# A change to a kernel

A Trainium2 kernel in raw Bass. Each change is traced through the code before it is run; then its result is given, and at the end why.

## The inputs

From the reference program:

~~~python
D_MODEL = 2048
BATCH = 1
SEQ = 128
DEPTH = 1
DEC_BATCH = 1
DEC_SEQ = 512
PAST_LEN = 256
GRID_W = 64
N_HEADS = 16
Q_LORA = 512
KV_LORA = 256
D_NOPE = 128
D_ROPE = 64
D_V = 128
ROPE_FREQS = D_ROPE // 4
ROPE_BASE = 10000.0
Q_BLOCK = 128
GM_WIDTH = 2048
GM_GROUPS = 8
GM_GC = GM_WIDTH // GM_GROUPS
CHUNK = 128
N_EXPERTS = 16
D_FF_EXPERT = D_MODEL // 2
EC_FACTOR = 2
IN_SPLITS = (Q_LORA, KV_LORA, D_ROPE, GM_WIDTH, GM_WIDTH, D_MODEL, D_MODEL)
IN_WIDTH = sum(IN_SPLITS)
EPS = 1e-6
kernel_name = "hybrid_mla_gmlp_ec_diffusion_step"
_drawn_inputs = setup_inputs
def setup_inputs(seed: int = 0) -> dict:
    key = jax.random.key(seed)
    ks = jax.random.split(key, 32)
    f = jnp.float32
    nrm = lambda k, shape, s: jax.random.normal(k, shape, f) * s
    L, D, H = DEPTH, D_MODEL, N_HEADS
    return {
        'x_prompt': nrm(ks[0], (BATCH, SEQ, D), 1.0),
        'x_sample': nrm(ks[1], (DEC_BATCH, DEC_SEQ, D), 1.0),
        'c': nrm(ks[2], (DEC_BATCH, D), 1.0),
        'cache_ckv': nrm(ks[3], (DEC_BATCH, L, PAST_LEN, KV_LORA), 1.0),
        'cache_krope': nrm(ks[4], (DEC_BATCH, L, PAST_LEN, D_ROPE), 1.0),
        'c_ctx': nrm(ks[5], (D,), 1.0),
        'g_attn': 1.0 + nrm(ks[6], (L, D), 0.02),
        'g_ffn': 1.0 + nrm(ks[7], (L, D), 0.02),
        'w_ada': nrm(ks[8], (L, D, 6 * D), 0.5 * D ** -0.5),
        'b_ada': nrm(ks[9], (L, 6 * D), 0.02),
        'w_in': nrm(ks[10], (L, D, IN_WIDTH), D ** -0.5),
        'g_qa': 1.0 + nrm(ks[11], (L, Q_LORA), 0.02),
        'w_qb': nrm(ks[12], (L, Q_LORA, H * (D_NOPE + D_ROPE)), Q_LORA ** -0.5),
        'g_kv': 1.0 + nrm(ks[13], (L, KV_LORA), 0.02),
        'w_uk': nrm(ks[14], (L, KV_LORA, H, D_NOPE), KV_LORA ** -0.5),
        'w_uv': nrm(ks[15], (L, KV_LORA, H, D_V), KV_LORA ** -0.5),
        'w_o_mla': nrm(ks[16], (L, H * D_V, D), (H * D_V) ** -0.5),
        'g_sgu': 1.0 + nrm(ks[17], (L, GM_WIDTH), 0.02),
        'w_s': nrm(ks[18], (L, GM_GROUPS, CHUNK, CHUNK), CHUNK ** -0.5),
        'b_s': 1.0 + nrm(ks[19], (L, GM_GROUPS, CHUNK), 0.02),
        'w_o_gm': nrm(ks[20], (L, GM_WIDTH, D), GM_WIDTH ** -0.5),
        'w_out': nrm(ks[21], (L, D, D), D ** -0.5),
        'w_router': nrm(ks[22], (L, D, N_EXPERTS), D ** -0.5),
        'w_e1': nrm(ks[23], (L, N_EXPERTS, D, D_FF_EXPERT), D ** -0.5),
        'w_e3': nrm(ks[24], (L, N_EXPERTS, D, D_FF_EXPERT), D ** -0.5),
        'w_e2': nrm(ks[25], (L, N_EXPERTS, D_FF_EXPERT, D), D_FF_EXPERT ** -0.5),
        'g_final': 1.0 + nrm(ks[26], (D,), 0.02),
    }
def setup_inputs(seed=0):
    import zlib
    import numpy as np
    out = dict(_drawn_inputs(seed))
    spreads = {}
    factors = {'cache_ckv': 8.0,
     'cache_krope': 8.0,
     'g_attn': 2.893,
     'g_ffn': 8.0,
     'g_qa': 8.0,
     'w_qb': 2.703,
     'g_kv': 2.708,
     'w_uk': 3.105,
     'g_sgu': 8.0,
     'b_s': 8.0,
     'g_final': 2.896}
    for name, (base, spread) in spreads.items():
        noise = np.random.default_rng([zlib.crc32(name.encode()), seed]).standard_normal(out[name].shape)
        drawn = base * np.exp(spread * noise) if base else spread * noise
        out[name] = __import__('jax').numpy.asarray(drawn.astype(out[name].dtype))
    for name, factor in factors.items():
        out[name] = (out[name] * factor).astype(out[name].dtype)
    return out
~~~

## The kernel

This version passes the check below. Parts that the changes do not touch are left out, as marked.

~~~python
from contextlib import ExitStack
import numpy as np
import concourse.bass as bass
from concourse import mybir
ALU = mybir.AluOpType
ACT = mybir.ActivationFunctionType
AX = mybir.AxisListType
F32 = mybir.dt.float32
F32R = mybir.dt.float32r
U32 = mybir.dt.uint32
P = 128
D = 2048
KT = D // P
N_CTX, N_LAT = 128, 512
N_TOK = N_CTX + N_LAT
# ... lines 16 to 24 left out
EXPERTS, D_FF = 16, D // 2
CAP_LAT, CAP_CTX = 2 * N_LAT // EXPERTS, 2 * N_CTX // EXPERTS
SLOTS = CAP_LAT + CAP_CTX
NC = 512
KG = 4
# ... lines 30 to 33 left out
LAT_KEYS = N_KEY - N_CTX
# ... lines 35 to 46 left out
    def new(self, name, shape, dtype):
        size = 4 * int(np.prod(shape[1:]))
        t = self.nc.alloc_sbuf_tensor_at(name, list(shape), dtype, offset=self.at)
        self.at += (size + 31) // 32 * 32
        assert self.at <= SBUF_TO, (name, self.at)
        return t
# ... lines 53 to 55 left out
    def sem(name):
        made.append(nc.alloc_semaphore(name))
        return made[-1]
# ... lines 59 to 62 left out
def load_piece(sp, st, n, slot, dst, src):
    sp.wait_ge(st.split, n + 1)
    sp.dma_start(dst, src).then_inc(st.landed[slot], 16)
def piece_hi(act, st, n, slot, uses, dst, src):
    act.wait_ge(st.landed[slot], 16 * uses)
    act.wait_ge(st.used, n + 1)
    act.activation(dst, src, ACT.Copy).then_inc(st.hi, 1)
def piece_lo(dve, st, n, dst, src, hi):
    dve.wait_ge(st.hi, n + 1)
    dve.tensor_tensor(dst, src, hi.bitcast(F32), ALU.subtract).then_inc(st.split, 1)
# ... lines 73 to 99 left out
def phase_front(nc, M, I, W, O):
    m = Map(nc, M.phase_at)
    hT_at = m.at
    M.hT_hi = m.new("hT_hi", [P, KT, N_TOK], F32R)
    M.hT_lo = m.new("hT_lo", [P, KT, N_TOK], F32R)
    M.hT_end = m.at
# ... lines 106 to 115 left out
    M.qk_at = m.at
# ... lines 117 to 134 left out
    M.qaT_hi, M.qaT_lo = (m.new(f"qaT_{h}", [P, KG, N_TOK], F32R) for h in ("hi", "lo"))
    m.at = kr_at
    M.krT_hi, M.krT_lo = (m.new(f"krT_{h}", [P, N_KEY], F32R) for h in ("hi", "lo"))
# ... lines 138 to 154 left out
    c_st = M.c_st
# ... lines 156 to 159 left out
    M.hw_raw = Map(nc, W.at).new("hw_raw", [P, 2, HW_ALL], F32)
    part = Map(nc, W.at + 4 * 2 * HW_ALL)
    M.hw_hi, M.hw_lo = (part.new(f"hw_{h}", [P, 2, HW_K + HW_N + HW_R], F32R) for h in ("hi", "lo"))
    first = Map(nc, M.phase_at)
    M.ckvT = first.new("ckvT", [P, 2, N_KEY], F32)
    M.ckvT_hi, M.ckvT_lo = (first.new(f"ckvT_{h}", [P, 2, N_KEY], F32R) for h in ("hi", "lo"))
    M.hw_in, M.kv_full, M.kv_in = [M.pool_sem("hw_in0"), M.pool_sem("hw_in1")], M.pool_sem("kv_full_in"), M.pool_sem("kv_in")
# ... lines 167 to 169 left out
    W_CHUNK = {c: c - 2 + 4 if c < GU else c - 6 if c < GA else c - 2 for c in range(2, N_CH)}
# ... lines 171 to 174 left out
    with ExitStack() as ctx:
        sem = phase_semaphores(ctx, nc, M)
        ps = [ctx.enter_context(nc.psum_tensor(f"i_ps{b}", [P, NC], F32)) for b in range(8)]
# ... lines 178 to 196 left out
        M.front_stored = [(st_sem[t], 16 * n_stores(N_CH)) for t in range(TT)] + [(mod_out, 64 * BLOCKS)]
# ... lines 198 to 213 left out
        def _(sp):
# ... lines 215 to 222 left out
            def load_in(n):
# ... lines 224 to 226 left out
                src = I["w_in_q"][g] if c == 0 else I["w_in_kv"][g] if c == 1 else I["w_in"][W_CHUNK[c], g]
                sp.dma_start(draw[n % 2][:, 0:KG * WIDTH[c]], src).then_inc(d_in[n % 2], 16)
# ... lines 229 to 266 left out
        def _(pool):
            pool.memset(M.ident[:], 0.0).then_inc(ident0, 1)
            pool.wait_ge(ident0, 1)
            pool.affine_select(out=M.ident[:], in_=M.ident[:], compare_op=ALU.not_equal, fill=1.0, base=0,
# ... lines 271 to 302 left out
            for dst, src in ((g_q[:], I["g_qa"].to_broadcast((P, Q_LORA))), (g_kv[:], I["g_kv"].to_broadcast((P, KV_LORA))),
                             (table[:], I["rope_rows"].rearrange("(t p) n -> p t n", p=P))):
                pool.dma_start(dst, src).then_inc(consts, 16)
# ... lines 306 to 345 left out
            for dst, src in ((M.krT_hi, M.kvT_hi_d[:, 2, :]), (M.krT_lo, M.kvT_lo_d[:, 2, :])):
                pool.dma_start(dst[:], src).then_inc(back_in, 16)
            for dst, src in ((M.qaT_hi, M.qaT_hi_d), (M.qaT_lo, M.qaT_lo_d)):
                for t in range(TT):
                    pool.dma_start(dst[:, :, bass.ts(t, P)], src[t].rearrange("p (j n) -> p j n", j=KG)).then_inc(back_in, 16)
# ... lines 351 to 362 left out
        def _(act):
# ... lines 364 to 437 left out
            act.activation(c_st[:, :, 0:2], csil[:].rearrange("p s t -> p t s"), ACT.Copy).then_inc(c_ok, 1)
# ... lines 439 to 472 left out
            for n in range(2):
                w = slice(0, split_width(n))
# ... lines 475 to 478 left out
        def _(dve):
# ... lines 480 to 500 left out
            def modulate(g):
                dve.wait_ge(mod_ok, 2 * g + 2)
                for k in range(KG):
                    h, j = k % 2, k // 2
                    for r, (a, b) in enumerate(((0, N_CTX), (N_CTX, N_TOK))):
# ... lines 506 to 534 left out
            def squares(done, n, src, dst):
                if n:
                    dve.wait_ge(done, n)
                dve.scalar_tensor_tensor(junk[:, 0:src.shape[-1]], src, 1.0, src, ALU.mult, ALU.mult, accum_out=dst).then_inc(done, 1)
# ... lines 539 to 576 left out
            def k_turned():
                for t in range(KEYT):
                    b = t % 2
                    dve.wait_ge(k_hi, t + 1)
                    src = ps[6 + b][:, 0:3 * P] if t < TT else past[:, t - TT, :]
                    dve.tensor_tensor(stg[b][1][:, 0:3 * P], src, stg[b][0][:, 0:3 * P].bitcast(F32), ALU.subtract).then_inc(k_lo, 1)
# ... lines 583 to 601 left out
            def gm_mixed(i):
                for t in range(TT):
                    dve.wait_ge(g_mm, TT * i + t + 1)
                    dve.wait_ge(acc_free, TT * (GU + i) + t + 1)
                    for h in range(2):
                        c = slice(h * GC, (h + 1) * GC)
                        ins = dve.scalar_tensor_tensor(ev[:, t, c], ps[6 + (TT * i + t) % 2][:, c], b_col[:, 2 * i + h:2 * i + h + 1], ev[:, t, c], ALU.add, ALU.mult)
                    ins.then_inc(g_mix, 1)
            dve.memset(c_st[:], 0.0).then_inc(c_zero, 1)
# ... lines 611 to 647 left out
            for n in range(2):
                w = slice(0, split_width(n))
# ... lines 650 to 652 left out
        def _(pe):
            def turn(t):
                pe.wait_ge(x_hat, t + 1)
                for q in range(4):
                    if t:
                        pe.wait_ge(*((ev_act, 2 * (t - 1) + q + 1) if q < 2 else (ev_dve, 2 * (t - 1) + q - 1)))
                    for j in range(4):
                        ins = pe.transpose(ps[q][:, bass.ts(j, P)], x_row[t % 3][:, bass.ts(4 * q + j, P)], M.ident[:])
                    ins.then_inc(x_tr, 1)
            def ada(g, q):
# ... lines 663 to 666 left out
                for i in range(2):
                    k = 2 * q + i
                    for j in range(4):
                        c0 = i * 4 * 2 * P + j * 2 * P
                        ins = pe.matmul(ps[5 + g % 2][32 * j:32 * j + 32, 0:2 * P], c_st[:, k, :], W.stage[:, n % 4, c0:c0 + 2 * P],
                                        start=(k == 0), stop=(k == KT - 1), skip_group_check=True)
                ins.then_inc(a_used, 1)
            def columns(g):
# ... lines 675 to 677 left out
                for h in range(2):
                    ins = pe.transpose(ps[7][:, bass.ts(h, P)], mod_rows[:, bass.ts(h, P)], M.ident[:])
# ... lines 680 to 696 left out
            def sum_rows(b):
# ... lines 698 to 703 left out
                for r in range(2):
                    for j in range(4):
                        ins = pe.matmul(ps[5][32 * j:32 * j + 32, :], one[:, r, :], acc[r][:, bass.ts(j, NC)],
                                        start=(r == 0), stop=(r == 1), skip_group_check=True)
                ins.then_inc(b_sum, 1)
            def q_turn(t):
# ... lines 710 to 712 left out
                for j in range(KG):
                    ins = pe.transpose(ps[6 + t % 2][:, bass.ts(j, P)], ev[:, t, bass.ts(j, P)], M.ident[:])
                ins.then_inc(q_tr, 1)
            def k_turn(t):
# ... lines 717 to 722 left out
                for j in range(2):
                    pe.transpose(ps[6 + t % 2][:, bass.ts(j, P)], ev[:, t, bass.ts(j, P)], M.ident[:])
                pe.transpose(ps[6 + t % 2][:, 2 * P:3 * P], kr[:, t, :], M.ident[:]).then_inc(k_tr, 1)
# ... lines 726 to 738 left out
            def gm_turn(i, t):
# ... lines 740 to 743 left out
                for j in range(KG):
                    ins = pe.transpose(ps[6 + n % 2][:, bass.ts(j, P)], ev[:, t, bass.ts(j, P)], M.ident[:])
# ... lines 746 to 796 left out
def phase_heads(nc, M, I, W):
# ... lines 798 to 801 left out
    prob_c = m.new("prob_ctx", [P, N_CTX], F32)
# ... lines 803 to 805 left out
    pT1 = [m.new(f"pT_{h}1", [P, LAT_KEYS // P, N_LAT], F32R) for h in ("hi", "lo")]
    red = m.new("softmax_cols", [P, 4, 3], F32)
    assert m.at <= M.phase_at
    M.x_raw_at = M.phase_at + 4 * (2 * KT + KG) * N_TOK
    M.x_raw = Map(nc, M.x_raw_at).new("xT_raw", [P, 2, KG, N_TOK], F32)
    M.proj_w_in, M.proj_x_in = [M.pool_sem(f"proj_w_in{b}") for b in range(4)], [M.pool_sem(f"proj_x_in{b}") for b in range(2)]
    M.x_hi, M.x_lo = (Map(nc, M.phase_at + 4 * h * KT * N_TOK).new(f"xT_{name}", [P, KT, N_TOK], F32R) for h, name in enumerate(("hi", "lo")))
    M.first_w_lo = Map(nc, M.phase_at + 4 * 2 * KT * N_TOK).new("w_first_lo", [P, PIECE], F32R)
# ... lines 814 to 819 left out
    pT = [[m.new(f"pT_{h}0", [P, LAT_KEYS // P, N_LAT], F32R) for h in ("hi", "lo")]]
    pTc = two("pTc", [P, N_CTX])
    pT.append(pT1)
    assert m.at <= M.x_raw_at <= M.qk_at
    LT = N_LAT // P
    HALF = LAT_KEYS // 2
    with ExitStack() as ctx:
        sem = phase_semaphores(ctx, nc, M)
        pair = [ctx.enter_context(nc.psum_tensor(f"h_ps{b}", [P, 2, NC], F32)) for b in range(4)]
# ... lines 829 to 836 left out
        M.o_out = o_out
# ... lines 838 to 848 left out
        def own(n):
            return slice(D_ROPE * (n % 2), D_ROPE * (n % 2) + D_ROPE)
# ... lines 851 to 854 left out
        def cols(u):
            return slice(2 * (u % 2), 2 * (u % 2) + 1)
# ... lines 857 to 880 left out
        def _(act):
# ... lines 882 to 891 left out
            def evac_qr(n):
                act.wait_ge(rot_sum, 2 * (n // 2) + 2)
                act.activation(qr[n % 2][own(n), :], rot[n // 2 % 2][own(n), :], ACT.Copy).then_inc(e_hi, 1)
# ... lines 895 to 918 left out
            def evac_o(a):
# ... lines 920 to 922 left out
                act.activation(o_sb[a % 2][:, 0:N_CTX], pair[1][:, 1, 0:N_CTX], ACT.Copy)
                act.activation(o_sb[a % 2][:, N_CTX:], pair[1][:, 0, :], ACT.Copy).then_inc(o_ev, 1)
# ... lines 925 to 971 left out
        def _(dve):
            lo = lambda out, src, hi: dve.tensor_tensor(out, src, hi.bitcast(F32), ALU.subtract)
            def weights(n):
                b = n % 2
                dve.wait_ge(w_hi, n + 1)
                w = slice(0, split_width(n))
# ... lines 978 to 995 left out
            def evac_qr(n):
                dve.wait_ge(e_hi, 4 * n + 2)
                lo(qr[n % 2][own(n + 1), :], rot[n // 2 % 2][own(n), :], qr[n % 2][own(n), :]).then_inc(e_lo, 1)
# ... lines 999 to 1007 left out
            def top(a, u):
# ... lines 1009 to 1014 left out
                both = slice(0, 2) if u == 0 else cols(u)
                dve.tensor_scalar(red[:, 1, both], red[:, 0, both], -SM_SCALE, None, ALU.mult).then_inc(neg_ok, 1)
            def divide(a, u):
                dve.wait_ge(exp_ok, tile(a, u))
                both = slice(0, 2) if u == 0 else cols(u)
# ... lines 1020 to 1039 left out
            for a in range(LAST):
                top(a, 0)
# ... lines 1042 to 1047 left out
                top(a, 1)
# ... lines 1049 to 1052 left out
                top(a, 2)
# ... lines 1054 to 1057 left out
                top(a, 3)
# ... lines 1059 to 1062 left out
            top(LAST, 0)
            turn_lo(LAST - 1, 3)
            top(LAST, 1)
# ... lines 1066 to 1069 left out
            top(LAST, 2)
            turn_lo(LAST, 1)
            divide(LAST, 2)
            top(LAST, 3)
# ... lines 1074 to 1084 left out
        def _(pe):
# ... lines 1086 to 1104 left out
            def proj_k(n):
# ... lines 1106 to 1109 left out
                for half in range(2):
                    for k in range(2):
                        c = slice(half * N_KEY // 2, (half + 1) * N_KEY // 2)
# ... lines 1113 to 1128 left out
            def scores(a, u):
# ... lines 1130 to 1148 left out
                for h in range(2):
                    ins = one(out[:, h, :], rows, N_CTX + h * HALF, N_CTX + (h + 1) * HALF)
                if u == 0:
                    ins = one(ctx_scores(), slice(0, P), 0, N_CTX)
                ins.then_inc(s_done, 1)
            def turn(a, u):
                pe.wait_ge(p_ok, tile(a, u))
                if u == 0:
                    pe.transpose(ctx_scores(), prob_c[:], M.ident[:])
                for k in range(LAT_KEYS // P):
                    ins = pe.transpose(lat_scores(a, u)[:, k // 3, bass.ts(k % 3, P)], prob[u % 2][:, bass.ts(k, P)], M.ident[:])
                ins.then_inc(t_done, 1)
            def mix(a):
# ... lines 1162 to 1165 left out
                product(pe, pair[1][:, 1, 0:N_CTX], v[b][0][:, 0, :], v[b][1][:, 0, :], pTc[b][0][:], pTc[b][1][:], True, True)
# ... lines 1167 to 1205 left out
            mix(LAST)
def phase_projects(nc, M, I, W):
    m = Map(nc, M.phase_at)
    x_hi, x_lo = M.x_hi, M.x_lo
    m.at += 2 * 4 * KT * N_TOK
    side = m.new("side", [P, TT, NC], F32)
    assert m.at == M.x_raw_at
    x_raw = M.x_raw
    m.at += 4 * 2 * KG * N_TOK
    more = m.new("more", [P, TT, NC], F32)
# ... lines 1216 to 1228 stand in the diff
    third_xg = Map(nc, W.hi_at + 8 * PIECE).new("xg_third", [P, 4, NC], F32)
    wide = lambda t: t.rearrange("p (j n) -> p j n", j=KG)
    last_T = Map(nc, M.phase_at).new("xg_last_T", [P, KG, N_TOK], F32)
    last_xg = Map(nc, M.phase_at + 4 * KT * N_TOK).new("xg_last", [P, TT, NC], F32)
    by_j = lambda x, t: x[:, :, bass.ts(t, P)]
    M.xg = [[wide(first_xg[:, i, t, :]) for t in range(TT)] for i in range(2)]
    M.xg.append([wide(third_xg[:, t, :] if t < 4 else more[:, t, :]) for t in range(TT)])
    M.xg.append([wide(last_xg[:, t, :]) for t in range(TT)])
    N_CH = D // NC
    GM, MLA, OUT = range(3)
    XT = {GM: M.obT, MLA: M.oaT, OUT: M.mT}
# ... lines 1240 to 1242 left out
    M.ew_landed = [M.pool_sem(f"ew_landed{n}") for n in range(8)]
    with ExitStack() as ctx:
        new = phase_semaphores(ctx, nc, M)
        sem = lambda n: new(f"proj_{n}")
        ps = [ctx.enter_context(nc.psum_tensor(f"p_ps{b}", [P, NC], F32)) for b in range(8)]
        w_in, w_h, w_split, w_used = M.proj_w_in, sem("w_hi"), sem("w_split"), sem("w_used")
        x_in, x_h, x_l = M.proj_x_in, sem("x_hi"), sem("x_lo")
        acc_ready, acc_free = sem("acc_ready"), sem("acc_free")
        side_in = [M.pool_sem(f"proj_side_in{t}") for t in range(TT)]
        gate_in, stored = M.pool_sem("proj_gate_in"), [M.pool_sem(f"proj_stored{t}") for t in range(TT)]
        turn_out = [M.pool_sem(f"proj_turn_out{b}") for b in range(2)]
        res, tr, tr_ev = sem("res"), sem("tr"), sem("tr_ev")
        w_r_in, shift_in, ones_ok = sem("w_router_in"), sem("shift2_in"), sem("ones_ok")
# ... lines 1256 to 1261 stand in the diff
        stage = lambda n: W.stage[:, n % 4, :]
        def chunk(s, i):
            return N_CH * s + i
        def wait_acc(engine, s, i, t):
            if t < TT - 1:
                engine.wait_ge(acc_ready, (TT - 1) * chunk(s, i) + t + 1)
            else:
                engine.wait_ge(w_used, KG * (chunk(s, i) + 1))
        def wait_free_group(engine, s, g):
            if s:
# ... lines 1272 to 1275 left out
        def _(sp):
# ... lines 1277 to 1279 left out
            def load_x(s, g):
                if x_at(s, g) >= 2:
                    sp.wait_ge(x_l, x_at(s, g) - 1)
                if s == MLA and g == 0:
                    for b in range(2):
                        sp.wait_ge(M.o_out[b], 16 * (HEADS // 2))
                if s == OUT:
                    for b in range(2):
                        sp.wait_ge(turn_out[b], 16 * ((TT * (g + 1) + 1 - b) // 2))
                src = XT[s].rearrange("(g j p) n -> g p j n", g=KG, j=KG)[g]
                sp.dma_start(x_raw[:, g % 2], src).then_inc(x_in[g % 2], 16)
            for g in range(1, KG):
                load_x(GM, g)
            for n in range(KG, N_PIECES):
# ... lines 1294 to 1300 stand in the diff
                if s == GM and r == KG:
                    load_x(MLA, 0)
                    load_x(MLA, 1)
                if s == MLA and r in (PER - 5, PER - 1):
                    load_x(OUT, (r - PER + 5) // 4)
                if s > GM and r == 2:
                    load_x(s, 2)
                if s == MLA and r == 3:
                    load_x(s, 3)
            for q in range(4):
                sp.wait_ge(w_split, N_PIECES - 3 + q)
                sp.dma_start(W.stage[:, q, :], I["w_e1"][0, q]).then_inc(M.ew_landed[q], 16)
        @block.gpsimd
        def _(pool):
# ... lines 1315 to 1320 left out
                    if s == MLA:
                        pool.dma_start(more[:, t, :], tile(M.ma, t, i)).then_inc(side_in[t], 16)
            def load_gate(i):
                for r in range(2):
                    pool.dma_start(gate[:, r, :], M.mod[r:r + 1, 2 * D + i * NC:2 * D + (i + 1) * NC].to_broadcast((P, NC))).then_inc(gate_in, 16)
            def load_gain(i):
                for r in range(2):
                    pool.dma_start(gain[:, r, :], M.mod[r:r + 1, 4 * D + i * NC:4 * D + (i + 1) * NC].to_broadcast((P, NC))).then_inc(gain_in, 16)
                pool.dma_start(g_row, I["g_ffn"][:, bass.ts(i, NC)].to_broadcast((P, NC))).then_inc(gain_in, 16)
            pool.memset(ones[:], 1.0).then_inc(ones_ok, 1)
            load(GM, 0, TT - 1)
# ... lines 1332 to 1337 stand in the diff
                    pool.wait_ge(res, TT * c + t + 1)
                    if s == MLA and i < N_CH - 1:
                        n = TT * i + t
                        pool.wait_ge(tr_ev, n + 1)
                        pool.dma_start(M.mT.rearrange("(j p) n -> p j n", p=P)[:, i * KG:(i + 1) * KG, bass.ts(t, P)],
                                       turned[:, n % 2]).then_inc(turn_out[n % 2], 16)
                    elif s != MLA:
                        dst = M.ma if s == GM else M.xn
                        pool.dma_start(tile(dst, t, i), side[:, t, :]).then_inc(stored[t], 16)
                if s == MLA and i == N_CH - 1:
                    load_gate(0)
# ... lines 1349 to 1368 left out
        def _(act):
# ... lines 1370 to 1401 left out
            def xg_turned(i, t):
                n = TT * i + t
                act.wait_ge(xg_tr, n + 1)
                if i < N_CH - 1:
                    if n:
                        act.wait_ge(logit, n)
                    dst, src = wide(xg_T), ps[5]
                else:
                    dst, src = by_j(last_T, t), ps[t]
                act.activation(dst, wide(src[:]), ACT.Copy).then_inc(xg_ev, 1)
# ... lines 1412 to 1436 left out
            act.activation(ones[:, 0:1], M.ident[:, 0:1], ACT.Sqrt)
# ... lines 1438 to 1441 left out
        def _(dve):
            sub = lambda out, src, hi: dve.tensor_tensor(out, src, hi.bitcast(F32), ALU.subtract)
# ... lines 1444 to 1465 left out
                        dve.wait_ge(turn_out[b], 16 * (8 - b))
                dve.tensor_tensor(M.xg[i][t], wide(side[:, t, :]), wide(gain[:, min(t, 1), :]), ALU.mult).then_inc(xg_ok, 1)
            def shift_products():
                dve.wait_ge(tr, TT * N_CH)
                dve.wait_ge(w_r_in, 32)
                dve.wait_ge(shift_in, 32)
                for r in range(2):
                    dve.tensor_tensor(shift_w[:, :, r, :], w_rp[:], shift_c[:, r, :].rearrange("p (k e) -> p k e", e=1).to_broadcast((P, KT, EXPERTS)),
                                      ALU.mult).then_inc(shift_mul, 1)
            def logit_added(i):
# ... lines 1476 to 1482 stand in the diff
                        ins = dve.tensor_copy(M.logitT[:, a:b], src)
                    ins.then_inc(logit_sum, 1)
            def combine(s, i):
                c = chunk(s, i)
                if s == OUT:
                    dve.wait_ge(gate_in, 32 * (i + 1))
                for t in range(TT):
                    wait_acc(dve, s, i, t)
                    dve.wait_ge(side_in[t], 16 * (c + 1 if s == GM else 2 * c + 2 - N_CH if s == MLA else c + 1 + N_CH))
                    if s == OUT:
# ... lines 1493 to 1544 left out
        def _(pe):
# ... lines 1546 to 1563 left out
            def turn(i, t):
# ... lines 1565 to 1573 left out
                for j in range(KG):
                    ins = pe.transpose(ps[5 + n % 2][:, bass.ts(j, P)], more[:, t, bass.ts(j, P)], M.ident[:])
                ins.then_inc(tr, 1)
            def turn_xg(i, t):
# ... lines 1578 to 1581 left out
                        pe.wait_ge(xg_ev, n)
                    out = ps[5]
                else:
                    out = ps[t]
                for j in range(KG):
                    ins = pe.transpose(out[:, bass.ts(j, P)], M.xg[i][t][:, j, :], M.ident[:])
                ins.then_inc(xg_tr, 1)
            def route(i, t):
                pe.wait_ge(xg_ev, TT * i + t + 1)
                if i and t < 2:
                    pe.wait_ge(logit_sum, 2 * i - 1 + t)
# ... lines 1593 to 1601 stand in the diff
                pe.wait_ge(ones_ok, 1)
                for k in range(KT):
                    ins = pe.matmul(ps[7][:, 0:2 * EXPERTS], ones[:], shift_w[:, k].rearrange("p r e -> p (r e)"), start=(k == 0), stop=(k == KT - 1))
                ins.then_inc(shift_sum, 1)
            for n in range(N_PIECES):
                c, g = n // KG, n % KG
                turning = g == 1 and chunk(MLA, 0) < c <= chunk(OUT, 0)
                i = c - 1 - chunk(OUT, 0)
                for t in range(TT):
                    dense(n, t)
                    if turning:
                        turn(c - 1 - chunk(MLA, 0), t)
                    if i >= 0 and g == 2:
                        if t:
                            route(i, t - 1)
                        turn_xg(i, t)
                    if i >= 0 and g == 3 and t == 0:
                        route(i, TT - 1)
                    if n == N_PIECES - 1:
                        if t >= 1:
                            turn_xg(N_CH - 1, t - 1)
                        if t >= 2:
                            route(N_CH - 1, t - 2)
                if c == chunk(OUT, 0) and g == 3:
                    sum_shift()
            turn_xg(N_CH - 1, TT - 1)
            route(N_CH - 1, TT - 2)
            route(N_CH - 1, TT - 1)
def phase_experts(nc, M, I, W, O):
    PB, NP = 8, 24
    N0 = 2 * PB
    LEAD, NS, NW = 3, 8, 3
    X_END = 4 * KT * N_TOK
    m = Map(nc, M.phase_at)
    xg = m.new("xg", [SLOTS, D + 16], F32)
    xT_hi, xT_lo = (m.new(f"xgT_{h}", [P, KT, SLOTS], F32R) for h in ("hi", "lo"))
    second = Map(nc, M.phase_at + X_END)
    xT2_hi, xT2_lo = (second.new(f"xgT2_{h}", [P, KT, SLOTS], F32R) for h in ("hi", "lo"))
    shift = Map(nc, M.x_raw_at + 4 * D).new("shift2_rows", [SLOTS, D], F32)
# ... lines 1641 to 1664 left out
    affT = m.new("r_affT", [EXPERTS, N_TOK], F32)
    val = m.new("r_val", [EXPERTS, SLOTS], F32)
    idx = m.new("r_idx", [EXPERTS, SLOTS], U32)
    idx_f = m.new("r_idx_f", [EXPERTS, SLOTS], F32)
    assert m.at <= M.phase_at + 2 * X_END + X_END // 4 * 3 + 4 * 4 * NC
    rows_lat, rows_ctx = m.new("rows_lat", [CAP_LAT, 1], U32), m.new("rows_ctx", [CAP_CTX, 1], U32)
# ... lines 1671 to 1678 left out
    N_F = len(f_x)
    LAST = EXPERTS - 1
    stage = lambda slot: W.stage[:, slot, :] if slot < 4 else more_stage[slot - 4][:]
    TXG = ((0, 6), (6, 12), (12, 16))
    with ExitStack() as ctx:
        sem = phase_semaphores(ctx, nc, M)
        pair = [ctx.enter_context(nc.psum_tensor(f"e_ps{b}", [P, 2, NC], F32)) for b in range(4)]
        s = Stream(sem, "ew", NS, NW, M.ew_landed)
        gathered, scattered = M.pool_sem("gathered"), M.pool_sem("scattered")
        idx_g, idx_s, passed, y_free, gate_in = sem("idx_g"), sem("idx_s"), sem("e_passed"), sem("y_free"), sem("gate2_in")
# ... lines 1689 to 1696 stand in the diff
            *(sem(f"f_{n}") for n in ("sq", "sum", "var", "std", "inv", "ok", "rows")), M.pool_sem("last_out"))
        l_x, l_sq, l_sum, l_var, l_std, l_inv, l_ok, l_warm, l_half, l_raw = (sem(f"last_{n}") for n in ("x", "sq", "sum", "var", "std", "inv", "ok", "warm", "half", "raw"))
        clear_finished(nc, M)
        block = ctx.enter_context(nc.Block(no_gpsimd_drain=True))
        E13 = [I[n] for n in ("w_e1", "w_e3")]
        E2 = I["w_e2"]
        @block.sync
        def _(sp):
            def load(n, slot, src):
                load_piece(sp, s, n, slot, stage(slot), src)
# ... lines 1707 to 1718 left out
            for a, b, r in ((0, CAP_LAT, 1), (CAP_LAT, SLOTS, 0)):
# ... lines 1720 to 1725 left out
            for a, b, r in ((0, CAP_LAT, 1), (CAP_LAT, SLOTS, 0)):
# ... lines 1727 to 1742 left out
        def _(pool):
# ... lines 1744 to 1770 left out
            pool.wait_ge(pick_ok, 2)
# ... lines 1772 to 1803 left out
            pool.indirect_dma_start(out=O["y_prompt"][0], out_offset=bass.IndirectOffsetOnAxis(ap=rows_ctx[:, 0:1], axis=0),
                                    in_=xg[CAP_LAT:SLOTS, 0:D], in_offset=None).then_inc(last_out, 16)
            for t in range(1, TT):
                pool.wait_ge(f_out[t], 32)
            pool.indirect_dma_start(out=O["y_sample"][0], out_offset=bass.IndirectOffsetOnAxis(ap=rows_lat[:, 0:1], axis=0),
                                    in_=xg[0:CAP_LAT, 0:D], in_offset=None).then_inc(last_out, 16)
# ... lines 1810 to 1814 left out
        def turned_rows(e, g, hi):
            a, b = TXG[g]
            own = (xT2_hi, xT2_lo) if isinstance(e, int) and e == 1 else (xT_hi, xT_lo)
            return own[0 if hi else 1][:, a:b, :], turn_bank(e, g)[:, 0:(b - a) * SLOTS].rearrange("p (k n) -> p k n", n=SLOTS)
        @block.scalar
        def _(act):
# ... lines 1821 to 1825 left out
            def rows_hi(e, g):
                act.wait_ge(x_tr, 3 * e + g + 4)
                dst, src = turned_rows(e, g, True)
                act.activation(dst, src, ACT.Copy).then_inc(x_hi, 1)
# ... lines 1830 to 1851 left out
            act.activation(sm[:, 2, 0:1], M.ident[:, 0:1], ACT.Exp).then_inc(warm, 1)
            act.wait_ge(warm, 1)
            act.wait_ge(neg, 1)
            for t in range(TT):
                act.activation(aff[:, t, :], logits[:, t, :], ACT.Exp, bias=sm[:, 1, t:t + 1],
                               accum_out=sm[:, 2, t:t + 1]).then_inc(ex, 1)
# ... lines 1858 to 1899 left out
            for j in range(4 * PB):
# ... lines 1901 to 1906 left out
                if j == 8:
                    act.activation(rst[:, 3:4], M.ident[0:SLOTS, 0:1], ACT.Sqrt).then_inc(l_warm, 1)
# ... lines 1909 to 1926 left out
        def _(dve):
            dve.sem_inc(s.split, NS)
            sub = lambda out, src, part: dve.tensor_tensor(out, src, part.bitcast(F32), ALU.subtract)
# ... lines 1930 to 1933 left out
            def rows_lo(e, g):
                dve.wait_ge(x_hi, 3 * e + g + 1)
                dst, src = turned_rows(e, g, False)
                sub(dst, src, turned_rows(e, g, True)[0]).then_inc(x_lo, 1)
            def rows_scaled(e, g):
                if g == 0:
                    dve.wait_ge(gathered, 16 * e + 16)
                c = slice(TXG[g][0] * P, TXG[g][1] * P)
# ... lines 1942 to 1986 left out
            dve.wait_ge(log_tr, 1)
            for t in range(TT):
                dve.scalar_tensor_tensor(logits[:, t, :], pair[1][:, 0, bass.ts(t, EXPERTS)], st[:, 3, t:t + 1], M.shift_logit[:, min(t, 1), :],
                                         ALU.mult, ALU.add).then_inc(log_ok, 1)
            dve.wait_ge(log_ok, TT)
            dve.tensor_reduce(sm[:, 0, :], logits[:], AX.X, ALU.max).then_inc(top, 1)
            dve.wait_ge(top, 1)
            dve.tensor_scalar(sm[:, 1, :], sm[:, 0, :], -1.0, None, ALU.mult).then_inc(neg, 1)
            dve.tensor_copy(inv_rows[:], st[:, 3, :].rearrange("p (t n) -> p t n", n=1).to_broadcast((P, TT, 16))).then_inc(inv, 1)
            for t in range(TT):
                dve.wait_ge(ex, t + 1)
                dve.reciprocal(sm[:, 3, t:t + 1], sm[:, 2, t:t + 1]).then_inc(ex_inv, 1)
# ... lines 1999 to 2017 stand in the diff
            dve.tensor_scalar(idx_f[:, 0:CAP_LAT], idx_f[:, 0:CAP_LAT], float(N_CTX), None, ALU.add).then_inc(picks, 1)
            dve.wait_ge(pick_tr, 1)
            dve.tensor_copy(rows[:], pair[3][0:SLOTS, 0, EXPERTS:2 * EXPERTS]).then_inc(pick_ok, 1)
            dve.tensor_copy(gates[:], pair[3][0:SLOTS, 0, 0:EXPERTS]).then_inc(pick_ok, 1)
            dve.tensor_scalar(rows_lat[:], pair[3][0:CAP_LAT, 0, 2 * EXPERTS - 1:2 * EXPERTS], -float(N_CTX), None, ALU.add).then_inc(rows_y_ok, 1)
            dve.tensor_copy(rows_ctx[:], pair[3][0:CAP_CTX, 0, 3 * EXPERTS - 1:3 * EXPERTS]).then_inc(rows_y_ok, 1)
            dve.wait_ge(issued, 1)
            lo(0, 0, None)
            lo(1, 1, None)
            dve.wait_ge(shift_in, 32)
# ... lines 2028 to 2070 left out
            def last_hidden_lo(c):
                dve.wait_ge(h_hi, LAST + 1 + c)
                part = slice(c * HK // 2, (c + 1) * HK // 2)
# ... lines 2074 to 2110 left out
        def _(pe):
            pe.sem_inc(s.used, NW)
            pe.sem_inc(y_ev, 1)
            def turn_rows(e, g):
# ... lines 2115 to 2121 left out
                for k in range(a, b):
                    ins = pe.transpose(turn_bank(e, g)[:, bass.ts(k - a, SLOTS)], xg[:, bass.ts(k, P)], M.ident[0:SLOTS, 0:SLOTS])
                ins.then_inc(x_tr, 1)
            def up(n, q, w, out, t_hi=xT_hi, t_lo=xT_lo):
                pe.wait_ge(s.split, n + 1 + NS)
                for j in range(2):
                    k = 2 * q + j
                    for c in range(2):
                        cols = slice(j * D_FF + c * NC, j * D_FF + (c + 1) * NC)
                        ins = product(pe, out[0:SLOTS, c, :], t_hi[:, k, :], t_lo[:, k, :], W.hi[:, w, cols], W.lo[:, w, cols], k == 0, k == KT - 1)
                ins.then_inc(s.used, 1)
            def turn_hidden(e):
                pe.wait_ge(hid_ok, e + 1)
                pe.wait_ge(y_ev, 2 * e + 1)
                for k in range(HK):
                    ins = pe.transpose(pair[3][:, k // (HK // 2), bass.ts(k % (HK // 2), SLOTS)], hid[:, bass.ts(k, P)], M.ident[0:SLOTS, 0:SLOTS])
                ins.then_inc(h_tr, 1)
            def last_up(n, w):
                pe.wait_ge(s.split, n + 1 + NS)
                for c in range(2):
                    for j in range(2):
                        k = KT - 2 + j
                        cols = slice(j * D_FF + c * NC, j * D_FF + (c + 1) * NC)
                        ins = product(pe, pair[1][0:SLOTS, c, :], xT_hi[:, k, :], xT_lo[:, k, :], W.hi[:, w, cols], W.lo[:, w, cols], False, k == KT - 1)
                    ins.then_inc(s.used if c else l_half, 1)
            def last_turn(c):
                pe.wait_ge(hid_ok, LAST + 1 + c)
                pe.wait_ge(y_ev, 2 * LAST + 1)
                for k in range(HK // 2):
                    ins = pe.transpose(pair[3][:, c, bass.ts(k, SLOTS)], hid[:, c * NC + k * P:c * NC + (k + 1) * P], M.ident[0:SLOTS, 0:SLOTS])
                ins.then_inc(h_tr, 1)
            def down(e, n, c, q, w):
# ... lines 2154 to 2156 left out
                for j in range(2):
                    k = 2 * q + j
                    for cc in range(2):
                        cols = slice(j * D // 2 + cc * NC, j * D // 2 + (cc + 1) * NC)
                        ins = product(pe, pair[2 + c][0:SLOTS, cc, :], hT_hi[:, k, :], hT_lo[:, k, :], W.hi[:, w, cols], W.lo[:, w, cols], k == 0, k == HK - 1)
                ins.then_inc(s.used, 1)
            def down_plain(c, q, j):
                pe.wait_ge(s.landed[j % NS], 16 * (N0 // NS + NP // NS * (LAST - 1) + j // NS + 1))
                for jj in range(2):
                    k = 2 * q + jj
                    for cc in range(2):
                        cols = slice(jj * D // 2 + cc * NC, jj * D // 2 + (cc + 1) * NC)
                        ins = pe.matmul(pair[2 + c][0:SLOTS, cc, :], hT_raw[:, k, :], stage(j % NS)[:, cols], start=(k == 0), stop=(k == HK - 1))
                ins.then_inc(s.used, 1)
            def body(i, turned=(xT_hi, xT_lo), rows=True):
# ... lines 2172 to 2176 left out
                turn_hidden(i)
                for q in range(PB):
                    up(n0 + PB + q, q, (N0 + PB + q) % NW, pair[1], *turned)
                for c in range(2):
                    for q in range(PB // 2):
                        j = 2 * PB + 4 * c + q
                        down(i, n0 + j, c, q, (N0 + j) % NW)
                        if j == 16 and rows:
                            turn_rows(i + 2, 0)
                            turn_rows(i + 2, 1)
# ... lines 2187 to 2193 stand in the diff
                out = pair[2][0:EXPERTS, 0, bass.ts(t - 1, P)] if t else pair[2][0:EXPERTS, 1, 0:P]
                pe.transpose(out, aff[:, t, :], M.ident[:]).then_inc(aff_tr, 1)
            pe.wait_ge(picks, 1)
            pe.transpose(pair[3][0:SLOTS, 0, 0:EXPERTS], val[:], M.ident[0:EXPERTS, 0:EXPERTS])
            pe.transpose(pair[3][0:SLOTS, 0, EXPERTS:2 * EXPERTS], idx_f[:], M.ident[0:EXPERTS, 0:EXPERTS])
            pe.transpose(pair[3][0:CAP_CTX, 0, 2 * EXPERTS:3 * EXPERTS], idx_f[:, CAP_LAT:SLOTS], M.ident[0:EXPERTS, 0:EXPERTS]).then_inc(pick_tr, 1)
            for g in range(3):
                turn_rows(0, g)
            for q in range(PB):
                for g in range(3):
# ... lines 2204 to 2244 left out
def rope_angles():
    t = np.arange(N_LAT)
# ... lines 2247 to 2249 left out
def constants():
# ... lines 2251 to 2253 left out
    cos[N_CTX:] = np.cos(a)[:, :, None, :]
    sin[N_CTX:] = np.stack([-np.sin(a), np.sin(a)], 2)
# ... lines 2256 to 2261 left out
def build(nc, I, O, phases=99):
    outer = ExitStack()
    M, W = Names(), Names()
    M.finished = []
    M.pool_sem = lambda name: outer.enter_context(nc.semaphore(name))
    keep = Map(nc, SBUF_FROM)
    M.ident = keep.new("ident", [P, P], F32)
    M.c_st = keep.new("c_st", [P, KT, 32], F32)
# ... lines 2270 to 2275 left out
    M.phase_at = keep.at
    dram = lambda name, shape: nc.dram_tensor(name, shape, F32, kind="Internal").ap()
    M.mod = dram("mod", [2, 6 * D])
    M.acts = dram("acts", [N_TOK, 4 * D])
    M.oaT = dram("oaT", [D, N_TOK])
    M.ma = dram("ma", [N_TOK, D])
    M.mT = dram("mT", [D, N_TOK])
    M.xn = dram("xn", [N_TOK, D])
    M.h2 = dram("h2", [N_TOK, D + 16])
    M.obT = dram("obT", [D, N_TOK])
    rounded = lambda name, shape: nc.dram_tensor(name, shape, F32R, kind="Internal").ap()
    M.qaT_hi_d, M.qaT_lo_d = (rounded(f"qaT_{h}_d", [TT, P, KG * P]) for h in ("hi", "lo"))
    M.kvT_hi_d, M.kvT_lo_d = (rounded(f"kvT_{h}_d", [P, 3, N_KEY]) for h in ("hi", "lo"))
    M.ckvT_d = dram("ckvT_d", [P, 2, N_TOK])
# ... lines 2290 to 2332 left out
_OUTS = {"y_prompt": (1, N_CTX, D), "y_sample": (1, N_LAT, D), "new_ckv": (1, 1, N_CTX, KV_LORA), "new_krope": (1, 1, N_CTX, D_ROPE)}
def kernel(**inputs):
# ... lines 2335 to 2337 left out
    arrays, I, O = {}, {}, {}
    front = {n: np.asarray(inputs[n]) for n in ("c", "c_ctx", "g_attn", "w_ada", "b_ada")}
    mix = {n: np.asarray(inputs[n]) for n in ("cache_ckv", "cache_krope", "w_s", "b_s")}
    own = {n: np.asarray(inputs[n]) for n in ("w_qb", "w_uk", "w_uv")}
    rest = {n: a for n, a in inputs.items() if n not in own and n not in front and n not in mix and n != "w_in"}
# ... lines 2343 to 2347 left out
    for name, a in {**rest, **constants(), **front_inputs(**front), **mix_inputs(**mix), **head_weights(**own)}.items():
        a = np.ascontiguousarray(laid_out(name, np.asarray(a)))
        arrays[f"in_{name}"] = a
        I[name] = nc.dram_tensor(f"in_{name}", a.shape, mybir.dt.from_np(a.dtype), kind="ExternalInput").ap()
# ... lines 2352 to 2356 left out
~~~

## The check

Each version is built for the chip and then run in the instruction-level simulator with its race detector on. The run must end, and the outputs must be finite and agree with the reference within bounds. A version can fail by a data race, a semaphore race, a deadlock, NaN or inf, wrong values, a read of memory that it has not written, or a refusal by the build. The simulator fills memory that was never written with NaN and refuses most reads of bytes that still belong to an earlier tile.

## Change 1, to the kernel above

~~~diff
--- before.py
+++ after.py
@@ -1216,13 +1216,14 @@
     turned = Map(nc, W.hi_at + 8 * PIECE).new("m_turned", [P, 2, KG, P], F32)
     rows = Map(nc, W.lo_at + 8 * PIECE)
     gate, gain = rows.new("gate1", [P, 2, NC], F32), rows.new("gain2", [P, 2, NC], F32)
-    w_r = m.new("w_router_sb", [P, KT, EXPERTS], F32)
+    w_r = M.c_st
     w_rp = m.new("w_router_by_row", [P, KT, EXPERTS], F32)
     shift_c = m.new("shift2_cols", [P, 2, KT], F32)
     ones = m.new("ones", [P, P], F32)
     M.shift_logit = m.new("shift_logit", [P, 2, EXPERTS], F32)
     M.squares = m.new("x_squares", [P, D // NC, TT], F32)
-    M.logitT = m.new("logitT", [EXPERTS, N_TOK], F32)
+    M.logitT = m.new("logitT", [P, N_TOK], F32)
+    M.part_sum = m.new("part_sum", [P, EXPERTS], F32)
     res_tmp, junk, xg_T, g_row = (more[:, t, :] for t in range(4))
     shift_w = junk.rearrange("p (k r e) -> p k r e", k=KT, r=2)
     first_xg = Map(nc, M.x_raw_at).new("xg_first", [P, 2, TT, NC], F32)
@@ -1256,6 +1257,7 @@
         gain_in, gain_ok, xg_ok, sq_ok = M.pool_sem("proj_gain_in"), sem("gain2_ok"), sem("xg_ok"), sem("sq_ok")
         xg_tr, xg_ev, logit, logit_sum = sem("xg_tr"), sem("xg_ev"), sem("logit"), sem("logit_sum")
         shift_mul, shift_sum, shift_ok = sem("shift_mul"), sem("shift_sum"), sem("shift_ok")
+        part_zero = sem("part_sum_zero")
         M.xn_stored, M.h2_stored = stored, [M.pool_sem(f"proj_h2_stored{i}") for i in range(D // NC)]
         clear_finished(nc, M)
         block = ctx.enter_context(nc.Block(no_gpsimd_drain=True))
@@ -1294,7 +1296,7 @@
                 load_w(n)
                 s, r = n // PER, n % PER
                 if s == MLA and r == KG:
-                    sp.dma_start(w_r[:], I["w_router"][0].rearrange("(k p) n -> p k n", p=P)).then_inc(w_r_in, 16)
+                    sp.dma_start(w_r[:, :, 0:EXPERTS], I["w_router"][0].rearrange("(k p) n -> p k n", p=P)).then_inc(w_r_in, 16)
                     for h in range(2):
                         sp.dma_start(shift_c[:, h, :], M.mod[h, 3 * D:4 * D].rearrange("(p k) -> p k", p=P)).then_inc(shift_in, 16)
                     sp.dma_start(w_rp[:], I["w_router"][0].rearrange("(p k) n -> p k n", p=P)).then_inc(w_r_in, 16)
@@ -1332,6 +1334,10 @@
             pool.wait_ge(w_used, 1)
             for t in range(TT - 1):
                 load(GM, 0, t)
+            pool.memset(M.part_sum[:], 0.0).then_inc(part_zero, 1)
+            pool.wait_ge(part_zero, 1)
+            for j in range(4):
+                pool.tensor_copy(M.part_sum[32 * j:32 * j + EXPERTS, :], M.ident[32 * j:32 * j + EXPERTS, 32 * j:32 * j + EXPERTS])
             for c in range(3 * N_CH):
                 s, i = c // N_CH, c % N_CH
                 for t in range(TT):
@@ -1476,7 +1482,7 @@
                 dve.wait_ge(logit, TT * i + TT)
                 if i:
                     dve.wait_ge(logit_sum, 2 * i)
-                for a, b, src in ((0, P, ps[6][0:EXPERTS, 0:P]), (P, N_TOK, ps[7][0:EXPERTS, :])):
+                for a, b, src in ((0, P, ps[6][:, 0:P]), (P, N_TOK, ps[7][:])):
                     if i:
                         ins = dve.tensor_tensor(M.logitT[:, a:b], M.logitT[:, a:b], src, ALU.add)
                     else:
@@ -1593,9 +1599,10 @@
                 if i == 0 and t < 2:
                     pe.wait_ge(shift_ok, 1)
                 x = wide(xg_T) if i < N_CH - 1 else by_j(last_T, t)
-                out = ps[7][0:EXPERTS, bass.ts(t - 1, P)] if t else ps[6][0:EXPERTS, 0:P]
                 for j in range(KG):
-                    ins = pe.matmul(out, w_r[:, KG * i + j, :], x[:, j, :], start=(j == 0), stop=(j == KG - 1))
+                    own = slice(32 * j, 32 * j + 32)
+                    out = ps[7][own, bass.ts(t - 1, P)] if t else ps[6][own, 0:P]
+                    ins = pe.matmul(out, w_r[:, KG * i + j, :], x[:, j, :], start=True, stop=True, skip_group_check=True)
                 ins.then_inc(logit, 1)
             def sum_shift():
                 pe.wait_ge(shift_mul, 2)
@@ -1689,8 +1696,8 @@
         x_tr, x_hi, x_lo, sil_ok, hid_ok, h_tr, h_hi, h_lo, y_ev = (
             sem(f"e_{n}") for n in ("x_tr", "x_hi", "x_lo", "sil_ok", "hid_ok", "h_tr", "h_hi", "h_lo", "y_ev"))
         sum2, var, std, inv, warm = (sem(f"r_{n}") for n in ("sum2", "var", "std", "inv", "warm"))
-        log_tr, log_ok, top, neg, ex, ex_inv, aff_ok, aff_tr, aff_ev, picked, picks, pick_tr, pick_ok = (
-            sem(f"r_{n}") for n in ("log_tr", "log_ok", "top", "neg", "ex", "ex_inv", "aff_ok", "aff_tr", "aff_ev", "picked", "picks", "pick_tr", "pick_ok"))
+        log_tr, log_ok, top, neg, ex, ex_inv, aff_ok, aff_tr, picked, picks, pick_tr, pick_ok = (
+            sem(f"r_{n}") for n in ("log_tr", "log_ok", "top", "neg", "ex", "ex_inv", "aff_ok", "aff_tr", "picked", "picks", "pick_tr", "pick_ok"))
         shift_in, x_sc, inv_out, issued = sem("r_shift_in"), sem("e_x_scaled"), M.pool_sem("r_inv_out"), sem("r_issued")
         f_in, f_out, g_in = [M.pool_sem(f"f_in{b}") for b in range(N_F)], [M.pool_sem(f"f_out{b}") for b in range(N_F)], sem("f_g_in")
         f_sq, f_sum, f_var, f_std, f_inv, f_ok, rows_y_ok, last_out = (
@@ -1999,19 +2006,19 @@
                 dve.wait_ge(ex_inv, t + 1)
                 dve.tensor_scalar(aff[:, t, :], aff[:, t, :], sm[:, 3, t:t + 1], None, ALU.mult).then_inc(aff_ok, 1)
             dve.wait_ge(aff_tr, TT)
-            dve.tensor_copy(affT[:, 0:N_LAT], pair[2][0:EXPERTS, 0, :]).then_inc(aff_ev, 1)
-            dve.tensor_copy(affT[:, N_LAT:], pair[2][0:EXPERTS, 1, 0:N_CTX]).then_inc(aff_ev, 1)
             n = 0
             rounds = [(0, N_LAT, 8 * r) for r in range(CAP_LAT // 8)] + [(N_LAT, N_TOK, CAP_LAT + 8 * r) for r in range(CAP_CTX // 8)]
-            dve.wait_ge(aff_ev, 2)
             for a, b, s0 in rounds:
                 v8 = val[:, s0:s0 + 8]
-                dve.max(v8, affT[:, a:b]).then_inc(picked, 1)
+                src = pair[2][0:EXPERTS, 0, :] if s0 == 0 else pair[2][0:EXPERTS, 1, 0:N_CTX] if s0 == CAP_LAT else affT[:, a:b]
+                dve.max(v8, src).then_inc(picked, 1)
                 n += 1
                 dve.wait_ge(picked, n)
-                dve.max_index(idx[:, s0:s0 + 8], v8, affT[:, a:b]).then_inc(picked, 1)
-                dve.match_replace(affT[:, a:b], v8, affT[:, a:b], -1.0).then_inc(picked, 1)
-                n += 2
+                dve.max_index(idx[:, s0:s0 + 8], v8, src).then_inc(picked, 1)
+                n += 1
+                if s0 not in (CAP_LAT - 8, SLOTS - 8):
+                    dve.match_replace(affT[:, a:b], v8, src, -1.0).then_inc(picked, 1)
+                    n += 1
                 dve.wait_ge(picked, n)
             dve.tensor_copy(idx_f[:], idx[:]).then_inc(picked, 1)
             dve.wait_ge(picked, n + 1)
@@ -2187,7 +2194,7 @@
                         if j == 20 and rows:
                             turn_rows(i + 2, 2)
             for t in range(TT):
-                ins = pe.transpose(pair[1][:, 0, bass.ts(t, EXPERTS)], M.logitT[:, bass.ts(t, P)], M.ident[0:EXPERTS, 0:EXPERTS])
+                ins = pe.matmul(pair[1][:, 0, bass.ts(t, EXPERTS)], M.logitT[:, bass.ts(t, P)], M.part_sum[:], start=True, stop=True)
             ins.then_inc(log_tr, 1)
             for t in range(TT):
                 pe.wait_ge(aff_ok, t + 1)
~~~

### Trace

1. Hunks in order.
 - `w_r` becomes `M.c_st` ([P, KT, 32]). `logitT` grows from 16 to 128 partitions, and `M.part_sum` [P, 16] is new.
 - Semaphore `part_zero` is new.
 - The router DMA fills `w_r[:, :, 0:EXPERTS]`.
 - The pool engine clears `part_sum` and copies four 16x16 blocks of `M.ident`.
 - `logit_added` reads all 128 partitions of `ps[6]` and `ps[7]`.
 - `route` gives each j its own 32 output partitions with `start=True, stop=True`.
 - `aff_ev` goes. The picking rounds read PSUM `pair[2]` first, and the last replace of each range goes.
 - The logit transpose becomes a matmul with `part_sum`.

2. Who writes `c_st` columns 16 to 31? `dve.memset(c_st[:], 0.0).then_inc(c_zero, 1)` clears all 32 columns, ACT fills `c_st[:, :, 0:2]`, and the new DMA covers columns 0 to 15 of every k, so the two old columns are overwritten. `M.c_st` comes from the `keep` map, below `W.at`, where the lowest phase map starts, so phase maps do not cover it. Columns 16 to 31 are zero, not unwritten. The `ada` readers belong to the front phase, two phases earlier. `shift_products` waits `w_r_in` 32, which is both router DMAs. PE reaches `route(0, 0)` through `shift_ok`, after that wait. Closed.

3. `route`, i=0, t=0: j=0..3 write `ps[6][0:32]`, `[32:64]`, `[64:96]`, `[96:128]`, columns 0:128, with lhsT `w_r[:, j, :]` of 32 columns. The `ada` matmuls use the same shape at `32 * j`. Middle trip i=1, t=2: k=4..7, `ps[7]` columns 128:256. Last, i=3, t=4: k=12..15, columns 384:512. Does `start=True` for t=2 destroy t=1? The Trainium skill (PSUM) says that first_mm clears bits over the bank and the written quadrants, not data. Each product is a complete group, so nothing has to accumulate later. All 128 partitions and all columns read are written.

4. Is `ps[7]` or `ps[6]` overwritten too early? For i>0, t=0 waits `logit_sum` 2i-1 and t=1 waits 2i. `logit_added` increments once for the `ps[6]` half and once for the `ps[7]` half, so 2i-1 and 2i mark exactly those reads of round i-1. Later t follow t=1 in PE order. For i=0, t<2 waits `shift_ok`. DVE waits `logit` TT*i+TT, and `route` still increments once per (i, t). The whole-partition evacuations and turns span the quadrants that were already in conflict terms. Closed.

5. Result of the split: `logitT[32j+e]` holds the sum over i of the k=4i+j partials, and rows 32j+16..31 hold zeros. `part_sum[32j+e, e]` is 1, because the diagonal 16x16 block of `ident` at 32j is an identity. The matmul `lhsT=logitT[:, tile]`, `rhs=part_sum` gives [128 tokens, 16], summing four partials: the complete logits. It is fp32 throughout, and only the summation order changes. Both operands have 128 partitions. Correct.

6. Who writes `part_sum` before PE reads it? `pool.memset(M.part_sum[:], 0.0).then_inc(part_zero, 1)`, then `pool.wait_ge(part_zero, 1)`, then four `pool.tensor_copy` without an increment. The copies are on disjoint partitions, start at 0, 32, 64, 96, and touch SBUF only, so GpSimd may run them. The wait orders them after the memset.

7. Is the last copy ordered before the matmul in `phase_experts`? No printed PE wait names it, and the block is `nc.Block(no_gpsimd_drain=True)`. The Trainium skill (PSUM) lists the GpSimd queue as strict FIFO, and the GPSIMD page warns that consecutive Pool instructions are no barrier between cores. After the copies, the pool runs the whole loop over c from 0 to 11, with waits such as `pool.wait_ge(res, TT * c + t + 1)` and many pool-issued DMAs whose completion (`stored`, `h2_stored`) is handed on through `M`. So in time the copies finish long before. Formal ordering comes from later pool instructions and the phase end, whose waits are left out. The printed lines do not show a violation, but the edge remains the weakest one.

8. Space: `w_r` frees 16*16*4 = 1024 B per partition and `part_sum` takes 64 B. `logitT` keeps 2560 B per partition, so the map shrinks by 960 B. Names kept for the experts (`shift_logit`, `squares`, `logitT`) move down 1024 B. The printed assert caps the expert map at `more[:, 4]`, below them. Maps in left-out lines cannot be checked.

9. Picking rounds: CAP_LAT=64, CAP_CTX=16, s0 = 0..56 and 64, 72. Round s0=0 reads `pair[2][0:16, 0, :]` after `dve.wait_ge(aff_tr, TT)`, and `match_replace` writes all of `affT[:, 0:512]`. s0=8 reads `affT`, after `wait_ge(picked, 3)`. s0=56 skips the replace, adding 2. s0=64 reads `pair[2][0:16, 1, 0:128]` and fills `affT[:, 512:640]`; s0=72 is last and skips. n = 7*3+2+3+2 = 28, and the final wait is 29. Is `affT` read unwritten? No: every read follows a replace that fills its whole range. Skipped replaces only affect data nobody reads. Closed.

10. Legality: each instruction has one PSUM tensor input with `v8` in SBUF. The Trainium skill (PSUM) allows VectorE reads of any dtype there, and exempts the match pairs from the one-PSUM-input rule. All operands start at partition 0.

11. With the `aff_ev` copies gone, does PE overwrite `pair[2]` while DVE still picks from it? After the aff transposes, PE's next printed line is `pe.wait_ge(picks, 1)`, and `picks` is raised by the DVE op after all rounds. The indices within a PSUM source are 0..511 or 0..127, as in `affT`, so the +N_CTX shift stays right. No printed wait on `aff_ev` remains.

12. Weighing: the arithmetic, PSUM flags, counts and zero columns hold. The riskiest new access is the PE read of `M.part_sum`, written by pool copies without an increment; it rests on the FIFO pool queue, the long pool loop with its later DMAs, and the phase end. A data race there is the main alternative. The forecast is a pass.

Verdict before the run: it passes the check (chance of passing: 72 in 100).

### Result

The version failed with a data race.

~~~text
RaceCondition: Single-core race (core 0)
READ(part_sum_12070) without proper synchronization with prior op WRITE(part_sum_12070) which is Pool instruction #178, but this READ is only synchronized with Pool instructions through #177.
Prior Instruction I-12220 :  PL TensorCopy wait:S[proj_part_sum_zero]>=1 out=[dt.float32@part_sum_12070_set:[[16, 16], [1, 16]]] in=[dt.float32@ident_49_set:[[128, 16], [1, 16]]] 
[cut]
~~~

## Why change 1 failed

Another version passed the same check. Against the failing version:

~~~diff
--- before.py
+++ after.py
@@ -1257,7 +1257,7 @@
         gain_in, gain_ok, xg_ok, sq_ok = M.pool_sem("proj_gain_in"), sem("gain2_ok"), sem("xg_ok"), sem("sq_ok")
         xg_tr, xg_ev, logit, logit_sum = sem("xg_tr"), sem("xg_ev"), sem("logit"), sem("logit_sum")
         shift_mul, shift_sum, shift_ok = sem("shift_mul"), sem("shift_sum"), sem("shift_ok")
-        part_zero = sem("part_sum_zero")
+        part_zero, part_ok = sem("part_sum_zero"), sem("part_sum_ok")
         M.xn_stored, M.h2_stored = stored, [M.pool_sem(f"proj_h2_stored{i}") for i in range(D // NC)]
         clear_finished(nc, M)
         block = ctx.enter_context(nc.Block(no_gpsimd_drain=True))
@@ -1337,7 +1337,7 @@
             pool.memset(M.part_sum[:], 0.0).then_inc(part_zero, 1)
             pool.wait_ge(part_zero, 1)
             for j in range(4):
-                pool.tensor_copy(M.part_sum[32 * j:32 * j + EXPERTS, :], M.ident[32 * j:32 * j + EXPERTS, 32 * j:32 * j + EXPERTS])
+                pool.tensor_copy(M.part_sum[32 * j:32 * j + EXPERTS, :], M.ident[32 * j:32 * j + EXPERTS, 32 * j:32 * j + EXPERTS]).then_inc(part_ok, 1)
             for c in range(3 * N_CH):
                 s, i = c // N_CH, c % N_CH
                 for t in range(TT):
@@ -1632,6 +1632,7 @@
                 if c == chunk(OUT, 0) and g == 3:
                     sum_shift()
             turn_xg(N_CH - 1, TT - 1)
+            pe.wait_ge(part_ok, 4)
             route(N_CH - 1, TT - 2)
             route(N_CH - 1, TT - 1)
 def phase_experts(nc, M, I, W, O):
~~~

The new line `pool.tensor_copy(M.part_sum[32 * j:32 * j + EXPERTS, :], ...)` issues four copies, and none of them raises a semaphore. Their reader is the new `pe.matmul(..., M.logitT[:, bass.ts(t, P)], M.part_sum[:], start=True, stop=True)` in `phase_experts`, on another engine.

The message names Pool #178, a TensorCopy that carries the wait `S[proj_part_sum_zero]>=1`, so it is the j = 0 copy. The read is synchronized only through #177, likely the memset. The message cuts off before the reader, so the matmul is likely, as the only printed read. A likely account of the limit: the pool itself waits on `part_zero`, so later pool signals vouch for the memset but not for copies that were only issued.

Rule, from the message and the GPSIMD page: completion reaches whatever waits on the instruction's semaphore. Pool issue order hands no completion to PE.

The repair declares `part_ok`, adds `.then_inc(part_ok, 1)` to each copy, 4 in all, and puts `pe.wait_ge(part_ok, 4)` ahead of PE's later matmul. That is a real ordering edge, so it cures the fault. On a chip (not run) nothing printed guarantees the order either, but the copies are issued before the pool's loop over `c` and the read comes in the next phase; whether stale data could ever be read is unclear.

The trace in hindsight. Step 7 went wrong. Step 6 had seen the four copies "without an increment"; step 7 saw the block with `no_gpsimd_drain=True`, then wrote "in time the copies finish long before" and "The printed lines do not show a violation". Elapsed time and a FIFO queue were taken for an ordering edge. Its sentence "Formal ordering comes from later pool instructions and the phase end" is refuted by the message, which finds the read synchronized with the pool only through #177. The waits it named, `pool.wait_ge(res, TT * c + t + 1)`, make the pool wait for others; they tell PE nothing about the copies. The `stored` increments belong to DMAs, whose completion does not stand for an earlier copy. The printed code showed that no semaphore was raised by the copies and that the block carries `no_gpsimd_drain=True`, a flag whose name gives no ground to count on a Pool drain at the phase end. Step 12 named this read as the riskiest and still forecast a pass.

Step 8 overstates its cap: `rows_lat` and `rows_ctx` are allocated after the printed assert. Its sums, 1024, 64 and 960 bytes, recount correctly, as do the counts 28 and 29 of step 9. No second fault was named.

To carry over. When a change adds Pool writes that another engine reads, even a phase later, find an increment that covers each write, such as one on the write itself, and the reader's wait for it; an early place in the queue or a later Pool DMA is no substitute.
